# Trunk of an SSD layer, an HGRN layer and two MLPs

A Trainium2 kernel in Tile, and a series of changes to it. Each change is traced through the code, then its result is given.

The kernel sends 512 tokens through an SSD layer, an MLP, an HGRN layer and a second MLP; each phase opens its own SBUF pool with `begin`, and the large products run as three `float32r` matmuls on high and low parts (`mm3`). In the HGRN phase the generator `hcore` handles two heads, and each of its yields lets `fill` run steps of `background`, whose jobs `qf`, `vg` and `out0` cost 0.65 a step. Weights arrive by DMA in three `raw` slots (`lift`), are split into `whi` and `wlo` with six slots each (`feed`), and are handed out by `take`. `vg` keeps four `pj` banks open at once, and `py0`, `py1`, `pt` and `pm` need one each of the eight banks per partition that the Trainium skill gives (page PSUM), so `pj` has four slots. `tc.manual_schedule` keeps PE, Activation and DVE in written order, and a slot passes on when the accesses of its last tile are done.

## The inputs

The reference program's inputs, by name, type and shape:

~~~text
x: float32 [1, 512, 1024]
p: float32 [2, 1, 512, 256]
ssd_w_in: float32 [1, 1024, 5152]
ssd_conv_w: float32 [1, 4, 3072]
ssd_conv_b: float32 [1, 3072]
ssd_dt_bias: float32 [1, 32]
ssd_a_log: float32 [1, 32]
ssd_d: float32 [1, 32]
ssd_norm_w: float32 [1, 2048]
ssd_w_out: float32 [1, 2048, 1024]
hgrn_w_in: float32 [1, 1024, 4096]
hgrn_lower_bounds: float32 [1, 1024]
hgrn_norm_w: float32 [1, 128]
hgrn_w_out: float32 [1, 1024, 1024]
ln_g: float32 [2, 2, 1024]
ln_b: float32 [2, 2, 1024]
mlp_w1: float32 [2, 1024, 4096]
mlp_w2: float32 [2, 4096, 1024]
ple_w_proj: float32 [2, 256, 1024]
ple_w_gate: float32 [2, 1024, 1024]
~~~

## The kernel

This version passes the check below. Parts that the changes do not touch are left out, as marked.

~~~python
from contextlib import ExitStack
import numpy as np
import concourse.bass as bass
from concourse import mybir
from concourse._compat import with_exitstack
F32 = mybir.dt.float32
F32R = mybir.dt.float32r
U8 = mybir.dt.uint8
AF = mybir.ActivationFunctionType
ALU = mybir.AluOpType
PSUM = bass.MemoryType.PSUM
P = 128
T = 512
NCH = 4
D = 1024
DI = 2048
NG = 4
FF = 4096
PLE = 256
ALPHA = 4.0 ** 0.25
EPS = 1e-5
LEAD = 100
RAWS = 3
FIRST = 1000
SOON = 40
EARLY = 60
PERIODS = ("TTTTTTTT",) + 3 * ("TTQTQTQTQTQTQTQ",) + ("QQQQQQQ",)
SUMS = (60, 300, 300, 300)
JOBS = "q2 q3 v2 q4 q5 q6 q7 v3 o".split()
FILL = (2.94, 1.15, 1.35, 1.95, 2.22)
VALUE_SUMS = 60
STEPS = (2.0, 2.0, 1.4, 1.33)
AHEAD = 6.0
READY = 4
LAST = 0.78
CONSTS = dict(ident=P, triu=P, eps=1, convw=96, convb=24, dskip=16, snw=16, dtc=2, hlb=8, hnw=1)
@with_exitstack
def trunk(ctx: ExitStack, tc, a):
    nc = tc.nc
    pool = lambda name, bufs, **kw: ctx.enter_context(tc.tile_pool(name=name, bufs=bufs, **kw))
    cpool = pool("consts", 1)
    raws = pool("raws", RAWS)
    whip = pool("whip", 6)
    wlop = pool("wlop", 6)
    b8 = pool("b8", 9)
    accp = pool("accp", 1)
    w4 = pool("w4", 2)
# ... lines 48 to 54 left out
    def nm(s):
        uid[0] += 1
        return f"{s}_{uid[0]}"
    def mk(p, shape, tag, dt=F32, **kw):
        return p.tile(list(shape), dt, tag=tag, name=nm(tag), **kw)
    def f32(t):
        return t.bitcast(F32)
    two = dict(xs=2, sz=2, cv=2, cm=2, cbm=2)
    mlp = dict(r=8, blk=2, sg=2)
    bufs = dict(ssd=dict(two, ss=2), mlp0=mlp, hgrn=dict(two, xs=4, sz=4, cv=4, y=2, pv=2, btok=2, sc=2, scb=2, qd=2), mlp1=mlp)
    phase = []
    def begin(name):
        if phase:
            phase[1].__exit__(None, None, None)
            phase.clear()
        phase.append(tc.tile_pool(name=name, bufs=1, reuse_waits="tile"))
        phase.append(phase[0].__enter__())
        phase.reverse()
        phase.append(bufs[name])
    def tmp(tag, shape, dt=F32):
        return mk(phase[0], shape, tag, dt, bufs=phase[2].get(tag, 1))
    def bank(p, tag):
        return mk(p, [P, T], tag)
    def bc(ap, axis, n):
        v = ap.unsqueeze(axis)
        shape = list(v.shape)
        shape[axis] = n
        return v.to_broadcast(shape)
    def unit(src, lead=LEAD):
        n = src.shape[1]
        with tc.high_priority(offset=lead):
            raw = mk(raws, [P, 1024], "raw")
            nc.sync.dma_start(raw[:, :n], src)
        return split(raw[:, :n], lead)
    def split(f, lead=LEAD):
        n = f.shape[1]
        with tc.high_priority(offset=lead):
            hi = mk(whip, [P, 1024], "whi", F32R)
            nc.scalar.copy(hi[:, :n], f)
            lo = mk(wlop, [P, 1024], "wlo", F32R)
            nc.vector.tensor_sub(lo[:, :n], f, f32(hi[:, :n]))
        return hi, lo
    def mm3(out, sh, sl, mh, ml, start, stop, **kw):
        nc.tensor.matmul(out, sh, mh, start=start, stop=False, **kw)
        nc.tensor.matmul(out, sh, ml, start=False, stop=False, **kw)
        nc.tensor.matmul(out, sl, mh, start=False, stop=stop, **kw)
    class Split:
        def __init__(self, n):
            self.hi = [mk(b8, [P, 4, T], "b8", F32R) for _ in range((n + 3) // 4)]
            self.lo = [mk(b8, [P, 4, T], "b8", F32R) for _ in range((n + 3) // 4)]
        def h(self, k, sl=slice(0, T)):
            return self.hi[k // 4][:, k % 4, sl]
        def l(self, k, sl=slice(0, T)):
            return self.lo[k // 4][:, k % 4, sl]
    def project(src, xs, ps, m=P, tok=slice(0, T)):
        hi, lo = src
        for k in range(8):
            c = slice(k * m, (k + 1) * m)
            mm3(ps[:m, tok], hi[:, c], lo[:, c], xs.h(k, tok), xs.l(k, tok), k == 0, k == 7)
    nc.gpsimd.memset(mk(pad, [P, 16], "pad"), 0.0)
    begin("ssd")
    acc = mk(accp, [P, NCH, D], "acc")
    with tc.high_priority(offset=FIRST):
        idle = tmp("sq", [P, T])
        nc.vector.memset(idle, 0.0)
# ... lines 120 to 123 left out
    four = [(mk(whip, [P, 2, T], "whi", F32R), mk(wlop, [P, 2, T], "wlo", F32R)) for _ in range(4)]
    with tc.high_priority(offset=FIRST):
        slots = [acc[:, k, :].rearrange("p (a t) -> p a t", a=2) for k in range(4)]
        slots += [mk(w4, [P, 2, T], "ab"[k % 2]) for k in range(4)]
# ... lines 128 to 132 left out
        for k in range(8):
            hi, lo = (v[:, k % 2, :] for v in four[k // 2])
            (nc.scalar.copy if k else nc.vector.tensor_copy)(x_s.h(k), slots[k][:, 0, :])
            nc.vector.tensor_sub(x_s.l(k), slots[k][:, 0, :], f32(x_s.h(k)))
            for i in range(0, T, T if k else 256):
                cs = slice(i, i + (T if k else 256))
                nc.scalar.copy(hi[:, cs], slots[k][:, 1, cs])
                nc.vector.tensor_sub(lo[:, cs], slots[k][:, 1, cs], f32(hi[:, cs]))
    cst = mk(cpool, [P, sum(CONSTS.values())], "cst")
# ... lines 142 to 156 left out
    def ln_params(i):
        g = mk(w4, [P, D], "a")
        b = mk(w4, [P, D], "b")
        nc.sync.dma_start(g, a["ln"][2 * i : 2 * i + 1, :].to_broadcast([P, D]))
        nc.sync.dma_start(b, a["ln"][2 * i + 1 : 2 * i + 2, :].to_broadcast([P, D]))
        return g, b
    def layer_norm(i, c, gb, sums=None):
# ... lines 164 to 166 left out
        if sums is None:
# ... lines 168 to 170 left out
            nc.vector.bn_aggr(mv, st.rearrange("p a b -> p (a b)"))
            nc.scalar.activation(sd, mv[:, 1:2], AF.Sqrt, bias=eps)
        else:
            nc.vector.tensor_scalar(mv[:, 0:1], sums[:, c, 0:1], sums[:, c, 1:2], -1.0 / D, ALU.add, ALU.mult)
            sq = mk(sm, [P, 2], "lnsq")
            for h in range(2):
                nc.scalar.activation(
                    tmp("cbm" if i == 2 else "sg", [P, T]), src[:, h * 512 : (h + 1) * 512], AF.Square, bias=mv[:, 0:1], accum_out=sq[:, h : h + 1]
                )
            nc.vector.tensor_add(mv[:, 1:2], sq[:, 0:1], sq[:, 1:2])
            nc.scalar.activation(sd, mv[:, 1:2], AF.Sqrt, scale=1.0 / D, bias=eps)
        rs = mk(sm, [P, 1], "lnrs")
        nc.vector.reciprocal(rs, sd)
# ... lines 184 to 186 left out
    def transpose_split(src, dst, c):
        sl = slice(c * P, (c + 1) * P)
        for q in range(2):
# ... lines 190 to 194 left out
            h = dst.hi[q][:, :, sl]
            with tc.high_priority(offset=SOON):
                nc.scalar.copy(h, v)
                nc.vector.tensor_sub(dst.lo[q][:, :, sl], v, f32(h))
            yield
    def out_part(units, n, xs, c, h, first, scale, last=False, sums=None):
        sl = slice(c * P, (c + 1) * P)
        ps = bank(psj, "pj")
        for k in range(n):
            hi, lo = units[k // 2]
            ks = slice((k % 2) * 512, (k % 2 + 1) * 512)
            mm3(ps, xs.h(k, sl), xs.l(k, sl), hi[:, ks], lo[:, ks], k == 0, k == n - 1)
        d = acc[:, c, h * 512 : (h + 1) * 512]
        with tc.high_priority(offset=SOON if last else 0):
            if scale is not None:
                nc.vector.scalar_tensor_tensor(d, ps, scale[:, c : c + 1], d, ALU.mult, ALU.add)
            elif first:
                nc.vector.scalar_tensor_tensor(d, d, ALPHA, ps, ALU.mult, ALU.add)
            elif sums is not None:
                nc.vector.tensor_tensor_reduce(d, ps, d, 1.0, 0.0, ALU.add, ALU.add, sums[:, c, h : h + 1])
            else:
                nc.vector.tensor_add(d, ps, d)
    def out_project(w, xs, first, after=None, turned=None, sums=None, scale=None):
        if after is not None:
            units = [unit(w[i]) for i in range(4)]
            for c in range(NCH):
                for h in range(2):
                    out_part(units[2 * h : 2 * h + 2], 4, xs, c, h, first, scale, True, sums)
                after(c)
                for _ in turned(c):
                    pass
        else:
            for h in range(2):
                units = [unit(w[2 * h + i]) for i in range(2)]
                for c in range(NCH):
                    out_part(units, 4, xs, c, h, first, scale)
    def norm(i):
        gb = ln_params(i)
        h_s = Split(8)
        sums = mk(sm, [P, NCH, 2], "lnsum") if i else None
        def chunk(c):
            with tc.high_priority(offset=SOON if c < 2 or i % 2 == 0 else 0):
                layer_norm(i, c, gb, sums)
        return h_s, chunk, lambda c: transpose_split(acc[:, c, :], h_s, c), sums
    def half_blocks(blk, z0, z1, p):
        ks = slice(2 * p, 2 * p + 2)
        a11, a12, a21, a22 = z0[:, :, 256:], z1[:, :, 256:], z0[:, :, :256], z1[:, :, :256]
        def put(name, f):
            hi, lo = blk[name][:, 0, ks, :], blk[name][:, 1, ks, :]
            nc.scalar.copy(hi, f)
            nc.vector.tensor_sub(lo, f, f32(hi))
        put("a11", a11)
# ... lines 247 to 258 left out
        def load(i, u, src):
            t[i][u] = tmp("r", [P, 1024])
            nc.sync.dma_start(t[i][u], src)
# ... lines 262 to 317 left out
    def mlp_and_gate(layer, h_s, last):
# ... lines 319 to 369 left out
        def turn(h, c):
            sl = slice(c * P, (c + 1) * P)
            pt = bank(pst, "pt")
            for j in range(4):
                nc.tensor.transpose(pt[:, j * P : (j + 1) * P], acc[:, c, h * 512 + j * P : h * 512 + (j + 1) * P], ident)
            v = pt.rearrange("p (j t) -> p j t", j=4)
            hh = x_n.hi[h][:, :, sl]
            nc.scalar.copy(hh, v)
            nc.scalar.copy(rows[c // 2][:, h, :, c % 2 * P : (c % 2 + 1) * P], v)
            nc.vector.tensor_sub(x_n.lo[h][:, :, sl], v, f32(hh))
        pps = {}
        def proj(c, pu, chunk=None, cs=slice(0, T)):
            ps = pps[c] = bank(*((psj, "pj") if c > 1 and pps else (psy, "py%d" % (c % 2))))
            sl = slice(c * P, (c + 1) * P) if chunk is None else slice(chunk * P, (chunk + 1) * P)
            for k in range(2):
                ks = slice(k * 512 + cs.start, k * 512 + cs.stop)
                mm3(ps[:, cs], p_s[0][:, k, sl], p_s[1][:, k, sl], pu[0][:, ks], pu[1][:, ks], k == 0, k == 1)
# ... lines 387 to 425 left out
        return x_n, rows, late
    def values4(xs, rows, late):
        w = [[[a["whvg"][4 * j + 2 * i + u] for u in range(2)] for j in range(2)] for i in range(2)]
        t1, t2, t3, t4 = weight_sums(w, VALUE_SUMS, nc.vector)
        a11, a12, a21, a22 = (rows[i][:, j] for i in range(2) for j in range(2))
        res = [[mk(w4, [P, 2, T], "ab"[i]) for i in range(2)] for _ in range(2)]
        def put(f):
            t = mk(b8, [P, 2, 4, 256], "b8", F32R)
            nc.scalar.copy(t[:, 0], f)
            nc.vector.tensor_sub(t[:, 1], f, f32(t[:, 0]))
            return lambda k, c: tuple(t[:, i, k, c * P : (c + 1) * P] for i in range(2))
        def part(i, j):
            sl = lambda c: slice((2 * i + c) * P, (2 * i + c + 1) * P)
            return lambda k, c: (xs.h(4 * j + k, sl(c)), xs.l(4 * j + k, sl(c)))
        def product(x, us, banks, start, drain):
            for c in range(2):
                for k in range(4):
                    hi, lo = us[k // 2]
                    ks = slice(k % 2 * T, (k % 2 + 1) * T)
                    mm3(banks[c], *x(k, c), hi[:, ks], lo[:, ks], start and k == 0, k == 3, skip_group_check=True)
                with tc.high_priority(offset=SOON):
                    drain(c, banks[c])
        def first(i, j):
            return lambda c, ps: nc.scalar.copy(res[j][i][:, c], ps)
        def more(i, j):
            return lambda c, ps: nc.vector.tensor_add(res[j][i][:, c], ps, res[j][i][:, c])
# ... lines 452 to 518 left out
    nc.scalar.activation(ea, alog, AF.Exp)
    da = row("xs")
    nc.vector.tensor_scalar(da, dt, ea, -1.0, ALU.mult, ALU.mult)
    cs = row("y")
    nc.vector.tensor_tensor_scan(cs, ones, da, 0.0, ALU.mult, ALU.add)
    csd = a["csd"]
    for c in range(NCH):
        nc.sync.dma_start(csd[:, c * P : (c + 1) * P], cs[32 * c : 32 * c + 32])
    wt = row("sz")
    nc.scalar.activation(wt, cs, AF.Exp, scale=-1.0, bias=cs[:, P - 1 : P])
    nc.vector.tensor_mul(wt, wt, dt)
    def dt_tail():
        pt = bank(pst, "pt")
        for i, src in enumerate((dt, cs, wt)):
            nc.tensor.transpose(pt[:, i * P : (i + 1) * P], src, ident)
        t = mk(cpool, [P, 3, NCH, 32], "toks")
        nc.vector.tensor_copy(t, pt[:, : 3 * P].rearrange("p (i c h) -> p i c h", i=3, c=NCH))
        return t[:, 0], t[:, 2], t[:, 1]
    def conv_silu(ps, i, out):
        cv = tmp("cv", [P, T])
        nc.scalar.activation(cv, ps, AF.Identity, scale=convw[:, i, 3:4], bias=convb[:, i : i + 1])
        for k in range(3):
            d = 3 - k
            nc.vector.scalar_tensor_tensor(cv[:, d:], ps[:, : T - d], convw[:, i, k : k + 1], cv[:, d:], ALU.mult, ALU.add)
        nc.scalar.activation(out, cv, AF.Silu)
    wssd = a["wssd"]
    def projected(i):
        if i < 4:
            return first[i]
        ps = bank(psj, "pj")
        project(unit(wssd[i - 4]), x_s, ps)
        return ps
    def bc_group(g):
        bcm = []
        for which in range(2):
            ps = projected(10 * g + which)
            t = tmp(("bm", "cm")[which], [P, T])
            conv_silu(ps, 16 + 4 * which + g, t)
            bcm.append(t)
        return bcm
    def bc_prep(bcm):
# ... lines 560 to 563 left out
        btok = tmp("btok", [P, 3, P])
        nc.scalar.copy(btok, pt[:, : 3 * P].rearrange("p (c n) -> p c n", c=3))
        pc = bank(psy, "py0")
        for c in range(NCH):
# ... lines 568 to 575 left out
    def xz(j):
        ps = projected(10 * (j // 4) + 2 + 2 * (j % 4))
        xs = tmp("xs", [P, T])
        conv_silu(ps, j, xs)
        if j == 1:
            toks.extend(dt_tail())
        ps = projected(10 * (j // 4) + 3 + 2 * (j % 4))
        sz = tmp("sz", [P, T])
        nc.scalar.activation(sz, ps, AF.Silu)
        return xs, sz
    def core(j, xs, sz, y, toks, btok, cbm, cm, ss=None):
        dt_tok, w_tok, cs_tok = toks
        csb = mk(w4, [P, 2, T], "a")
        nc.sync.dma_start(csb, bass.AP(tensor=csd.tensor, offset=csd.offset + 2 * j * T, ap=[[0, P], [T, 2], [1, T]]))
        pt = bank(pst, "pt")
        for c in range(NCH):
            nc.tensor.transpose(pt[:, c * P : (c + 1) * P], xs[:, c * P : (c + 1) * P], ident)
        xdt = tmp("xdt", [P, 8, 64])
        v = pt.rearrange("p (c h q) -> p (c h) q", c=NCH, h=2)
# ... lines 595 to 635 left out
        for c in range(1, NCH):
# ... lines 637 to 642 left out
            )
        nc.vector.scalar_tensor_tensor(y, xs, dskip[:, j : j + 1], yd, ALU.mult, ALU.add)
        nc.vector.tensor_mul(ecs, yo[:, P:], ecs)
        nc.vector.tensor_add(y[:, P:], y[:, P:], ecs)
        nc.vector.tensor_mul(y, y, sz)
        return ri
    def sq_sum(y, ss):
        sq = tmp("ss" if ss is None else "sq", [P, T])
        nc.scalar.activation(sq, y, AF.Square)
        if ss is None:
            return sq
        nc.vector.tensor_add(ss, ss, sq)
        return ss
    def rms_group(ss):
        pr = bank(pst, "pt")
        for c in range(NCH):
            for r in range(0, P, 64):
                nc.tensor.matmul(
                    pr[r : r + 64, 64 * c : 64 * c + 64], ss[:, c * P + r : c * P + r + 64], ones_s, start=True, stop=True
                )
        ri = mk(sm, [P, NCH], "ri")
        nc.scalar.activation(ri, pr[:, : 64 * NCH].rearrange("p (c n) -> p c n", c=NCH)[:, :, 0], AF.Sqrt, bias=eps)
        nc.vector.reciprocal(ri, ri)
        return ri
    def ssd_out(g, s, ri, *after):
        out_project(a["wso"][4 * g : 4 * g + 4], s, False, *after, scale=ri)
    pend = None
    ys = None
# ... lines 671 to 673 left out
    for j in range(17):
        nbcm = bc_group(j // 4) if j % 4 == 0 and j < 16 else None
        cur = xz(j) if j < 16 else None
        if j == 4:
            nc.sync.dma_start(acc, a["x"])
            for c in range(NCH):
                nc.vector.tensor_scalar(acc[:, c, :], acc[:, c, :], ALPHA, None, ALU.mult)
        if pend is not None:
            i = j - 1
            if i % 4 == 0:
# ... lines 684 to 686 left out
            y = tmp("y", [P, T])
            due = bool(outs) and (i % 4 == 1 or i == 15) and i != 13
            ri = core(i, *pend, y, toks, *prep, outs[0][2] if due else None)
            w = snw[:, i : i + 1]
            nc.scalar.activation(ys.h(i % 4), y, AF.Copy, scale=w)
            nc.vector.scalar_tensor_tensor(ys.l(i % 4), y, w, f32(ys.h(i % 4)), ALU.mult, ALU.subtract)
            ss = sq_sum(y, ss)
            if i % 4 == 3:
                outs.append((i // 4, ys, ss))
            if due:
                ssd_out(*outs.pop(0)[:2], ri)
        if nbcm is not None:
            bcm = nbcm
        pend = cur
    h_s, *after = norm(0)
    g, s, ss = outs.pop(0)
    ssd_out(g, s, rms_group(ss), *after)
    begin("mlp0")
    x_s, rows, late = mlp_and_gate(0, h_s, False)
    made = {}
    with tc.manual_schedule(engines={mybir.EngineType.PE}):
        values4(x_s, rows, late)
    begin("hgrn")
    lmask = mk(cpool, [P, 8, 32], "lmask", U8)
    lmf = mk(raws, [P, 1024], "raw")[:, :256].rearrange("p (m l) -> p m l", m=8)
    nc.sync.dma_start(lmf, a["lmask"])
    nc.vector.tensor_copy(lmask, lmf)
    scs = [tmp("sc", [P, NCH, P]) for _ in range(2)]
    scbs = [tmp("scb", [P, NCH, 32]) for _ in range(2)]
    for t in scs + scbs:
        nc.gpsimd.memset(t, 0.0)
    lb0 = mk(cpool, [P, 8], "lb0")
    nc.vector.tensor_sub(lb0, hlb, hlb)
    nc.scalar.activation(lb0, lb0, AF.Exp)
    lbr = mk(cpool, [P, 8], "lbr")
    nc.vector.reciprocal(lbr, lb0)
    nc.vector.tensor_mul(lb0, lb0, lbr)
    lb = mk(cpool, [P, 8], "lb")
    nc.vector.tensor_sub(lb, lb0, lb0)
    lbc = mk(cpool, [P, 8], "lbc")
    nc.vector.tensor_scalar(lbc, lb, -1.0, 1.0, ALU.mult, ALU.add)
    sources = []
    raised, ready = [], []
    def lift():
        if sources:
            raw = mk(raws, [P, 1024], "raw")
            with tc.high_priority(offset=LEAD):
                nc.sync.dma_start(raw, sources.pop(0))
            raised.append(raw)
    def feed(n=1):
        while n and raised and len(ready) < READY:
            ready.append(split(raised.pop(0), 0))
            lift()
            n -= 1
    def take():
        if not ready:
            feed()
        return ready.pop(0)
    def vg(i):
        pss = {}
        units = []
        res = [mk(w4, [P, 2, T], "ab"[half]) for half in range(2)]
        for j, c in ((j, c) for j in range(4) for c in range(NCH)):
            if j == len(units):
                units.append(take())
            if j == 0:
                pss[c] = bank(psj, "pj")
            hi, lo = units[j]
            sl = slice(c * P, (c + 1) * P)
            for k in range(2):
                ks = slice(k * 512, (k + 1) * 512)
                x = x_s.h(2 * j + k, sl), x_s.l(2 * j + k, sl)
                mm3(pss[c], *x, hi[:, ks], lo[:, ks], j + k == 0, j == 3 and k == 1)
                yield 0.65
            if j == 3:
                nc.scalar.copy(res[c // 2][:, c % 2], pss[c])
        for r in res:
            nc.scalar.activation(r[:, :, 256:], r[:, :, 256:], AF.Silu)
        made["vg", i] = res
    def qf(h):
        ps = []
        for w in range(2):
            hi, lo = take()
            ps.append(bank(psj, "pj"))
            for k in range(8):
                c = slice(k * P, (k + 1) * P)
                mm3(ps[w], hi[:, c], lo[:, c], x_s.h(k), x_s.l(k), k == 0, k == 7)
                yield 0.65
            if w == 0:
                q = tmp("xs", [P, T])
                nc.scalar.copy(q, ps[0])
        f = tmp("sz", [P, T])
        nc.scalar.activation(f, ps[1], AF.Sigmoid)
        nc.scalar.activation(f, f, AF.Identity, scale=lbc[:, h : h + 1], bias=lb[:, h : h + 1])
        kk = tmp("cv", [P, T])
        nc.scalar.activation(kk, ps[1], AF.Sigmoid, scale=-1.0)
        nc.scalar.activation(kk, kk, AF.Copy, scale=lbc[:, h : h + 1])
        made["qf", h] = q, f, kk
    def out0():
        for h in range(2):
            units = [take() for i in range(2)]
            for c in range(NCH):
                sl = slice(c * P, (c + 1) * P)
                ps = bank(psj, "pj")
                for k in range(4):
                    hi, lo = units[k // 2]
                    ks = slice((k % 2) * 512, (k % 2 + 1) * 512)
                    mm3(ps, halves[0].h(k, sl), halves[0].l(k, sl), hi[:, ks], lo[:, ks], k == 0, k == 3)
                    yield 0.65
                d = acc[:, c, h * 512 : (h + 1) * 512]
                nc.vector.scalar_tensor_tensor(d, d, ALPHA, ps, ALU.mult, ALU.add)
    for job in ["q0", "q1"] + JOBS:
        name, n = {"v": ("whvg", 4), "q": ("whq", 2), "o": ("who", 4)}[job[0]]
        sources += [a[name][n * int(job[1:] or 0) + j] for j in range(n)]
    def background():
        yield from qf(0)
        yield from qf(1)
        for job in JOBS:
            yield from {"v": vg, "q": qf}[job[0]](int(job[1])) if job != "o" else out0()
    bg = background()
    credit = [0.0]
    def need(*key):
        while key not in made:
            next(bg)
        return made[key]
    def fill(n):
        credit[0] += n
        while credit[0] > 0:
            n = next(bg, None)
            if n is None:
                return
            credit[0] -= n
    def blocks32(t):
        return t.rearrange("p (b u) -> p b u", u=32)
    def distant(near, qd, tot, u):
        sv = qd.rearrange("p k (s f u) -> p k s f u", f=4, u=u)
        tv = tot.rearrange("p (k s f) -> p k s f", k=T // 32, f=4)
        v2 = near[:, :, 64:80].rearrange("p k (s t u) -> p k s t u", t=2, u=u)
        v3 = near[:, :, 80:].rearrange("p k (s u) -> p k s u", u=u)
        for t in range(2):
            nc.vector.tensor_mul(v2[:, :, :, t], sv[:, :, :, 2 + t], bc(tv[:, :, :, 1 + t], 3, u))
        nc.vector.tensor_mul(v3, v2[:, :, :, 1], bc(tv[:, :, :, 1], 3, u))
    def enter_heads(h0):
        R = range(2)
        q, f, kk = ([need("qf", h0 + r)[n] for r in R] for n in range(3))
        near = [tmp("qd", [P, T // 32, 88]) for r in R]
        qd = [t[:, :, 32:64] for t in near]
        for r in R:
            nc.vector.tensor_mul(qd[r], blocks32(q[r]), blocks32(f[r]))
            distant(near[r], qd[r], f[r], 1)
        for r in R:
            nc.scalar.copy(near[r][:, :, :32], blocks32(q[r]))
        made["core", h0] = q, f, kk, near, qd
    def hcore(h0, s, i0):
        R = range(2)
        q, f, kk, near, qd = made.pop(("core", h0))
        py = lambda r: bank(psy, "py%d" % r)
        tokens = lambda c, b: (slice(b, b + 32), slice(c * P + b, c * P + b + 32))
        tot = f
        tots = [tmp("y", [P, T]) for r in R]
        toff = 0
        wide = {0: 0, 2: 32}
        keep = lambda to, mask, pc: nc.vector.copy_predicated(to, bc(mask, 1, NCH), pc)
        byblock = lambda t: t.rearrange("p (c b u) -> p c b u", c=NCH, u=32)
        for m in range(5):
            half = 1 << m
            if m in wide:
                pcs = [py(r) for r in R]
            for r in R:
                if m not in wide and m < 4:
                    continue
                n = 88 - wide[m] if m in wide else 16
                for c in range(NCH):
                    for b in range(0, P, 32):
                        bs, ts = tokens(c, b)
                        if m in wide:
                            at, qs = n * c, near[r][:, ts.start // 32, wide[m] :]
                        else:
                            at, qs = 224 + n * c, qd[r][:, ts.start + 16 : ts.stop]
                        nc.tensor.matmul(pcs[r][bs, at : at + n], kk[r][:, ts], qs, start=True, stop=True)
            nb = T // (2 * half)
            nt = []
            for r in R:
                kv = kk[r].rearrange("p (b two u) -> p b two u", two=2, u=half)
                tv = tot[r].rearrange("p (b two) -> p b two", two=2)
                nc.vector.tensor_mul(kv[:, :, 0, :], kv[:, :, 0, :], bc(tv[:, :, 1], 2, half))
                if m < 4:
                    old = qd[r].rearrange("p k (s two u) -> p k s two u", two=2, u=half)
                    new = old if m < 3 else q[r].rearrange("p (k s two u) -> p k s two u", k=T // 32, two=2, u=half)
                    ta = tot[r].rearrange("p (k s two) -> p k s two", k=T // 32, two=2)[:, :, :, 0]
                    nc.vector.tensor_mul(new[:, :, :, 1], old[:, :, :, 1], bc(ta, 3, half))
                    if m == 3:
                        nc.scalar.copy(new[:, :, :, 0], old[:, :, :, 0])
                        qd[r] = q[r]
                else:
                    qv = qd[r].rearrange("p (b two u) -> p b two u", two=2, u=half)
                    nc.vector.tensor_mul(qv[:, :, 1, :], qv[:, :, 1, :], bc(tv[:, :, 0], 2, half))
                nt.append(tots[r][:, toff : toff + nb])
                nc.vector.tensor_mul(nt[r], tv[:, :, 0], tv[:, :, 1])
            toff += nb
            tot = nt
            if m == 4:
                far = [t.rearrange("p k l -> p (k l)")[:, : 96 * NCH].rearrange("p (c d u) -> p c d u", c=NCH, u=32) for t in near]
                for r in R:
                    qv, tv = byblock(qd[r]), tot[r].rearrange("p (c b) -> p c b", c=NCH)
                    nc.vector.tensor_mul(far[r][:, :, :2], qv[:, :, 2:], bc(tv[:, :, 1:3], 3, 32))
                    nc.vector.tensor_mul(far[r][:, :, 2], far[r][:, :, 1], bc(tv[:, :, 1], 2, 32))
            if m == 1:
                for r in R:
                    distant(near[r], qd[r], tot[r], 4)
            for r in R if m not in wide else ():
                sc, scb, pc = scs[r], scbs[r], pcs[r]
                if m < 4:
# ... lines 900 to 903 left out
                    if w == 0:
                        keep(scb, lmask[:, 0], pc[:, :, :32])
                    pc = pc[:, :, 32 - wide[w] :]
                    m0 = 1 + 3 * (w // 2)
                    keep(scb, lmask[:, m0], pc[:, :, :32])
                    sv = scb.rearrange("p c (s f u) -> p c s f u", f=4, u=u)
                    mv = lmask.rearrange("p m (s f u) -> p m s f u", f=4, u=u)
                    v2 = pc[:, :, 32:48].rearrange("p c (s t u) -> p c s t u", t=2, u=u)
                    for t in range(2):
                        keep(sv[:, :, :, 2 + t], mv[:, m0 + 1, :, 2 + t], v2[:, :, :, t])
                    keep(sv[:, :, :, 3], mv[:, m0 + 2, :, 3], pc[:, :, 48:].rearrange("p c (s u) -> p c s u", u=u))
                elif m == 4:
                    pc = pc[:, 224:288].rearrange("p (c l) -> p c l", c=NCH)
                    keep(scb[:, :, 16:], lmask[:, 7, 16:], pc)
                    for b in range(0, P, 32):
                        bs = slice(b, b + 32)
                        nc.scalar.copy(sc[bs, :, bs], scb[bs])
            if m not in wide:
                feed()
                yield FILL[0] * STEPS[m // 2]
        row = lambda k, odd: 32 * (3 - k if odd else k)
        first = lambda k: 288 + 128 * (k == 2)
        runs = [[(0, 0), (0, 2)], [(1, 0), (1, 2), (2, 1), (2, 3)], [(2, 0), (2, 2), (1, 1), (1, 3)], [(0, 1), (0, 3)]]
        runs = [[(k, c, b) for k, c in run for b in range(k + 1, 4)] for run in runs]
        for r in R:
            qv = byblock(qd[r])
            for group in zip(*runs):
                for k, c, b in group:
                    g, at, s0 = row(k, c % 2), first(k) + 32 * ((3 - k) * (c // 2) + b - k - 1), c * P + 32 * k
                    qs = qv[:, c, b] if b == k + 1 else far[r][:, c, 2 if k == 0 and b == 3 else b - 2]
                    nc.tensor.matmul(pcs[r][g : g + 32, at : at + 32], kk[r][:, s0 : s0 + 32], qs, start=True, stop=True)
        nt = []
        for r in R:
            kv, tv = byblock(kk[r]), tot[r].rearrange("p (c b) -> p c b", c=NCH)
            wv = tots[r][:, toff : toff + 2 * NCH].rearrange("p (c b) -> p c b", c=NCH)
            nt.append(tots[r][:, toff + 2 * NCH : toff + 3 * NCH])
            nc.vector.tensor_mul(wv[:, :, 1], tv[:, :, 2], tv[:, :, 3])
            nc.vector.tensor_mul(wv[:, :, 0], tv[:, :, 1], wv[:, :, 1])
            nc.vector.tensor_mul(kv[:, :, :2], kv[:, :, :2], bc(wv, 3, 32))
            nc.vector.tensor_mul(kv[:, :, 2], kv[:, :, 2], bc(tv[:, :, 3], 2, 32))
            nc.vector.tensor_mul(nt[r], tv[:, :, 0], wv[:, :, 0])
        heads = [t.rearrange("p (c b) -> p c b", c=NCH)[:, :, 0] for t in tot]
        tot = nt
        def settle(r):
            qv = byblock(qd[r])
            nc.vector.tensor_mul(qv[:, :, 1], qv[:, :, 1], bc(heads[r], 2, 32))
            nc.vector.tensor_mul(qv[:, :, 2:], far[r][:, :, 0::2], bc(bc(heads[r], 2, 2), 3, 32))
            for k in range(3):
                for odd in range(2):
                    g, n = row(k, odd), 96 - 32 * k
                    pc = pcs[r][g : g + 32, first(k) : first(k) + 2 * n].rearrange("p (c l) -> p c l", c=2)
                    nc.scalar.copy(scs[r][32 * k : 32 * k + 32, odd::2, 32 * (k + 1) :], pc)
        yield FILL[0] * STEPS[3]
        kt = []
        for r in R:
            pt = bank(pst, "pt")
            for c in range(3):
                nc.tensor.transpose(pt[:, c * P : (c + 1) * P], kk[r][:, c * P : (c + 1) * P], ident)
            kt.append(tmp("btok", [P, 3, P]))
            nc.scalar.copy(kt[r], pt[:, : 3 * P].rearrange("p (c k) -> p c k", c=3))
            settle(1 - r)
            if r:
                feed()
            yield FILL[1]
        res = need("vg", h0 // 2)
        v = lambda c, r: res[c // 2][:, c % 2, r * P : (r + 1) * P]
        sg = lambda c, r: res[c // 2][:, c % 2, 256 + r * P : 256 + (r + 1) * P]
        sv = []
        for r in R:
            pss = py(1) if r else bank(psm, "pm")
            for c in range(3):
                nc.tensor.matmul(pss[:, c * P : (c + 1) * P], kt[r][:, c, :], v(c, r), start=True, stop=True)
            sv.append(tmp("pv", [P, 3, P]))
            nc.scalar.copy(sv[r][:, 0], pss[:, 0:P])
            for c in range(1, 3):
                nc.vector.scalar_tensor_tensor(
                    sv[r][:, c], sv[r][:, c - 1], tot[r][:, c : c + 1], pss[:, c * P : (c + 1) * P], ALU.mult, ALU.add
                )
            yield FILL[2]
        if h0 < 6:
            enter_heads(h0 + 2)
        feed()
        os = []
        for r in R:
            po = py(r)
            for c in range(NCH):
                sl = slice(c * P, (c + 1) * P)
                nc.tensor.matmul(po[:, sl], scs[r][:, c, :], v(c, r), start=True, stop=c == 0)
                if c:
                    nc.tensor.matmul(po[:, sl], qd[r][:, sl], sv[r][:, c - 1, :], start=False, stop=True)
            ms = mk(sm, [P, NCH], "hms")
            o = tmp("cbm", [P, NCH, P])
            for c in range(NCH):
                nc.scalar.activation(o[:, c, :], po[:, c * P : (c + 1) * P], AF.Square, accum_out=ms[:, c : c + 1])
            nc.scalar.activation(ms, ms, AF.Sqrt, scale=1.0 / P, bias=eps)
            ri = mk(sm, [P, NCH], "hri")
            nc.vector.reciprocal(ri, ms)
            for c in range(NCH):
                nc.vector.scalar_tensor_tensor(
                    o[:, c, :], po[:, c * P : (c + 1) * P], ri[:, c : c + 1], sg(c, r), ALU.mult, ALU.mult
                )
            os.append(o)
            yield FILL[3]
        for r in R:
            pt = bank(pst, "pt")
            for c in range(NCH):
                nc.tensor.transpose(pt[:, c * P : (c + 1) * P], os[r][:, c, :], ident)
            nc.scalar.activation(s.h(i0 + r), pt, AF.Copy, scale=hnw[:, 0:1])
            nc.vector.scalar_tensor_tensor(s.l(i0 + r), pt, hnw[:, 0:1], f32(s.h(i0 + r)), ALU.mult, ALU.subtract)
            feed()
            yield FILL[4]
    halves = []
    with tc.manual_schedule(engines={mybir.EngineType.PE, mybir.EngineType.Activation, mybir.EngineType.DVE}):
        for _ in range(RAWS):
            lift()
        feed(3)
        for h in range(0, 8, 2):
            if h % 4 == 0:
                halves.append(Split(4))
            if h == 0:
                enter_heads(0)
                fill(AHEAD)
            scale = 1.0 if h < 6 else LAST
            for n in hcore(h, halves[-1], h % 4):
                fill(n * scale)
        for _ in bg:
            pass
    h_s, *after = norm(2)
    out_project(a["who"][4:8], halves[1], False, *after)
    begin("mlp1")
    mlp_and_gate(1, h_s, True)
    phase[1].__exit__(None, None, None)
def _levels():
    i = np.arange(P)
    out = np.zeros((P, 8, 32), np.float32)
    s, l = i[:, None] % 32, i[None, :32]
    out[:, 0, :] = s == l
    for n, u in ((1, 1), (4, 4)):
        for d in range(3):
            out[:, n + d, :] = (s // u == l // u - d - 1) & (s // (4 * u) == l // (4 * u))
    out[:, 7, :] = (s < 16) & (l >= 16)
    return out
def _tiles_m(w):
    k, m = w.shape
    return np.ascontiguousarray(w.reshape(k // P, P, m // P, P).transpose(2, 1, 0, 3)).reshape(m // P, P, k)
def _tiles_g(w):
    k = w.shape[0]
    v = w.reshape(k // 512, 2, 2, P, 2, 512).transpose(0, 4, 1, 3, 2, 5)
    return np.ascontiguousarray(v).reshape(k // 128, P, D)
def _tiles_h(w):
    k = w.shape[0]
    v = w.reshape(k // 256, 2, P, 2, 512).transpose(3, 0, 2, 1, 4)
    return np.ascontiguousarray(v).reshape(k // 128, P, D)
def _tiles_vg(wv, wg):
    v = np.stack([wv, wg]).reshape(2, 4, 2, P, 4, 256).transpose(4, 1, 3, 2, 0, 5)
    return np.ascontiguousarray(v).reshape(16, P, 1024)
def _cols(v):
    return np.ascontiguousarray(v.reshape(-1, P).T)
def _rows(v):
    return np.ascontiguousarray(v.reshape(-1, P, v.shape[1]).transpose(1, 0, 2))
def kernel(**inputs):
# ... lines 1065 to 1083 left out
    dtc = np.tile(np.stack([g["ssd_dt_bias"][0], g["ssd_a_log"][0]], axis=1), (4, 1))
# ... lines 1085 to 1118 left out
    for name, v in arrays.items():
        v = np.ascontiguousarray(v)
        feeds[f"in_{name}"] = v
        args[name] = nc.dram_tensor(f"in_{name}", v.shape, mybir.dt.from_np(v.dtype), kind="ExternalInput").ap()
    args["csd"] = nc.dram_tensor("csd", (32, T), F32).ap()
    args["out"] = nc.dram_tensor("out_0", (T, D), F32, kind="ExternalOutput").ap()
    with _tile.TileContext(nc) as tc:
        trunk(tc, args)
    r = _run(nc, [feeds], core_ids=[0])
    return r.results[0]["out_0"].reshape(1, T, D)
~~~

## The check

Each version is built for the chip and then run in the instruction-level simulator with its race detector on. The run must end, and the outputs must be finite and agree with the reference within bounds. A version can fail by a data race (a PSUM bank conflict among them), a semaphore race, a deadlock, NaN or inf, wrong values, a read of memory that it has not written, or a refusal by the build. The simulator fills memory that was never written with NaN and refuses most reads of bytes that still belong to an earlier tile. Tile gives a tile its slot at its first write; tiles of one tag take their slots in the order in which the code first writes them, while other ready work may be reordered; a deadlock over slots is found when the kernel is built.

## Change 1, to the kernel above

~~~diff
--- before.py
+++ after.py
@@ -833,12 +833,12 @@
         qd = [t[:, :, 32:64] for t in near]
         for r in R:
             nc.vector.tensor_mul(qd[r], blocks32(q[r]), blocks32(f[r]))
-            distant(near[r], qd[r], f[r], 1)
-        for r in R:
             nc.scalar.copy(near[r][:, :, :32], blocks32(q[r]))
         made["core", h0] = q, f, kk, near, qd
     def hcore(h0, s, i0):
         R = range(2)
+        if h0 == 0:
+            enter_heads(0)
         q, f, kk, near, qd = made.pop(("core", h0))
         py = lambda r: bank(psy, "py%d" % r)
         tokens = lambda c, b: (slice(b, b + 32), slice(c * P + b, c * P + b + 32))
~~~

The change drops the `distant(near[r], qd[r], f[r], 1)` call from `enter_heads`, merges its two loops, and has `hcore` call `enter_heads(0)` when `h0 == 0`, besides the call already in the driver loop. Two things are to be checked: whether a second pair of `near` tiles can take the two `qd` slots, and whether columns 64 to 87 of `near` are written before the `m == 0` matmuls read them.

The driver's `enter_heads(0)` writes a first pair of `near` tiles, with one `tensor_mul` and one `nc.scalar.copy` each. The call inside `hcore` finds the same keys, since `need` removes nothing, and rebinds `made["core", 0]`. That drops the only handle on the first pair, whose last accesses are its own four writes, so the second pair takes the two `qd` slots.

A `near` tile has 88 columns per block. `enter_heads` now writes columns 32 to 63 through `qd` and 0 to 31 through the copy. Columns 64 to 87 belong to `distant`, whose next call stands under `if m == 1:`. At `m == 0`, `wide[0]` is 0 and `n` is 88, so the matmul reads `near[r][:, ts.start // 32, wide[m] :]` with its last 24 columns unwritten. `begin("hgrn")` opened this pool in space that the `mlp0` pool gave up, and bytes that no `hgrn` tile has written can still belong to an `mlp0` tile, such as an `r` tile that `load` filled. The simulator refuses the read; a chip would take leftover bytes into the scores.

Verdict: it reads memory that it has not written, or goes out of bounds.

Result: the version read memory that it had not written, or went out of bounds.

~~~text
RuntimeError: Attempt to read data for sbuf tensor qd_1179_6911 (id: 925) accessed memory that's potentially conflicting with
  - r_1080_6385 (line 59, id: 839)
~~~

## Change 2, to the kernel above

~~~diff
--- before.py
+++ after.py
@@ -733,6 +733,10 @@
             with tc.high_priority(offset=LEAD):
                 nc.sync.dma_start(raw, sources.pop(0))
             raised.append(raw)
+    due = []
+    def flush():
+        while due:
+            due.pop(0)()
     def feed(n=1):
         while n and raised and len(ready) < READY:
             ready.append(split(raised.pop(0), 0))
@@ -750,6 +754,8 @@
             if j == len(units):
                 units.append(take())
             if j == 0:
+                if c == 2:
+                    flush()
                 pss[c] = bank(psj, "pj")
             hi, lo = units[j]
             sl = slice(c * P, (c + 1) * P)
@@ -760,9 +766,11 @@
                 yield 0.65
             if j == 3:
                 nc.scalar.copy(res[c // 2][:, c % 2], pss[c])
-        for r in res:
-            nc.scalar.activation(r[:, :, 256:], r[:, :, 256:], AF.Silu)
-        made["vg", i] = res
+        def finish():
+            for r in res:
+                nc.scalar.activation(r[:, :, 256:], r[:, :, 256:], AF.Silu)
+            made["vg", i] = res
+        due.append(finish)
     def qf(h):
         ps = []
         for w in range(2):
@@ -773,16 +781,20 @@
                 mm3(ps[w], hi[:, c], lo[:, c], x_s.h(k), x_s.l(k), k == 0, k == 7)
                 yield 0.65
             if w == 0:
+                flush()
                 q = tmp("xs", [P, T])
                 nc.scalar.copy(q, ps[0])
-        f = tmp("sz", [P, T])
-        nc.scalar.activation(f, ps[1], AF.Sigmoid)
-        nc.scalar.activation(f, f, AF.Identity, scale=lbc[:, h : h + 1], bias=lb[:, h : h + 1])
-        kk = tmp("cv", [P, T])
-        nc.scalar.activation(kk, ps[1], AF.Sigmoid, scale=-1.0)
-        nc.scalar.activation(kk, kk, AF.Copy, scale=lbc[:, h : h + 1])
-        made["qf", h] = q, f, kk
+        def finish():
+            f = tmp("sz", [P, T])
+            nc.scalar.activation(f, ps[1], AF.Sigmoid)
+            nc.scalar.activation(f, f, AF.Identity, scale=lbc[:, h : h + 1], bias=lb[:, h : h + 1])
+            kk = tmp("cv", [P, T])
+            nc.scalar.activation(kk, ps[1], AF.Sigmoid, scale=-1.0)
+            nc.scalar.activation(kk, kk, AF.Copy, scale=lbc[:, h : h + 1])
+            made["qf", h] = q, f, kk
+        due.append(finish)
     def out0():
+        flush()
         for h in range(2):
             units = [take() for i in range(2)]
             for c in range(NCH):
@@ -807,7 +819,10 @@
     credit = [0.0]
     def need(*key):
         while key not in made:
-            next(bg)
+            if due:
+                flush()
+            else:
+                next(bg)
         return made[key]
     def fill(n):
         credit[0] += n
@@ -919,6 +934,7 @@
                         bs = slice(b, b + 32)
                         nc.scalar.copy(sc[bs, :, bs], scb[bs])
             if m not in wide:
+                flush()
                 feed()
                 yield FILL[0] * STEPS[m // 2]
         row = lambda k, odd: 32 * (3 - k if odd else k)
@@ -953,6 +969,7 @@
                     g, n = row(k, odd), 96 - 32 * k
                     pc = pcs[r][g : g + 32, first(k) : first(k) + 2 * n].rearrange("p (c l) -> p c l", c=2)
                     nc.scalar.copy(scs[r][32 * k : 32 * k + 32, odd::2, 32 * (k + 1) :], pc)
+        feed()
         yield FILL[0] * STEPS[3]
         kt = []
         for r in R:
@@ -962,8 +979,6 @@
             kt.append(tmp("btok", [P, 3, P]))
             nc.scalar.copy(kt[r], pt[:, : 3 * P].rearrange("p (c k) -> p c k", c=3))
             settle(1 - r)
-            if r:
-                feed()
             yield FILL[1]
         res = need("vg", h0 // 2)
         v = lambda c, r: res[c // 2][:, c % 2, r * P : (r + 1) * P]
@@ -1010,6 +1025,8 @@
                 nc.tensor.transpose(pt[:, c * P : (c + 1) * P], os[r][:, c, :], ident)
             nc.scalar.activation(s.h(i0 + r), pt, AF.Copy, scale=hnw[:, 0:1])
             nc.vector.scalar_tensor_tensor(s.l(i0 + r), pt, hnw[:, 0:1], f32(s.h(i0 + r)), ALU.mult, ALU.subtract)
+            if r:
+                flush()
             feed()
             yield FILL[4]
     halves = []
@@ -1028,6 +1045,7 @@
                 fill(n * scale)
         for _ in bg:
             pass
+        flush()
     h_s, *after = norm(2)
     out_project(a["who"][4:8], halves[1], False, *after)
     begin("mlp1")
~~~

The change queues the closing activations of `vg` and `qf` as `finish` closures in `due`, runs them at chosen `flush` calls, and moves one `feed`. Two things are to be checked: whether each `finish` that reads `ps[1]` is traced before the matmul that reuses its `pj` bank, and whether every key that `need` waits for enters `made` before its values are used.

`qf` takes `ps[0]`, runs eight `mm3` groups, calls `flush()`, copies `ps[0]` into `q`, and only then takes `ps[1]`. Every job flushes once before it queues its own `finish`, so `due` holds one closure at most. At the flush of `qf` the older `ps[1]` and the new `ps[0]` fill two of four `pj` slots. In `vg` an older `ps[1]`, `pss[0]` and `pss[1]` make three, and `if c == 2:` flushes ahead of `pss[2]`, so four `pss` tiles find four slots. The `finish` of `vg` touches only `res`. `out0` flushes first and reads each `ps` directly. Each reader thus precedes the matmul that reuses its bank.

The background's keys are now set inside `finish`. While its key is missing, `need` flushes a non-empty `due` and otherwise calls `next(bg)`, which in time queues the closure. It returns only with the key present, and the activations that write `f`, `kk` and the Silu halves are traced ahead of the `made` line. The moved `feed` keeps the `READY` limit.

Verdict: it passes the check.

Result: the version passed the check.

## Change 3, on top of change 2

~~~diff
--- before.py
+++ after.py
@@ -26,7 +26,7 @@
 EARLY = 60
 PERIODS = ("TTTTTTTT",) + 3 * ("TTQTQTQTQTQTQTQ",) + ("QQQQQQQ",)
 SUMS = (60, 300, 300, 300)
-JOBS = "q2 q3 v2 q4 q5 q6 q7 v3 o".split()
+JOBS = "q2 q3 q4 q5 v2 q6 q7 v3 o".split()
 FILL = (2.94, 1.15, 1.35, 1.95, 2.22)
 VALUE_SUMS = 60
 STEPS = (2.0, 2.0, 1.4, 1.33)
@@ -726,7 +726,7 @@
     lbc = mk(cpool, [P, 8], "lbc")
     nc.vector.tensor_scalar(lbc, lb, -1.0, 1.0, ALU.mult, ALU.add)
     sources = []
-    raised, ready = [], []
+    raised, ready, cores = [], [], []
     def lift():
         if sources:
             raw = mk(raws, [P, 1024], "raw")
@@ -734,8 +734,8 @@
                 nc.sync.dma_start(raw, sources.pop(0))
             raised.append(raw)
     due = []
-    def flush():
-        while due:
+    def flush(n=0):
+        while len(due) > n:
             due.pop(0)()
     def feed(n=1):
         while n and raised and len(ready) < READY:
@@ -745,7 +745,10 @@
     def take():
         if not ready:
             feed()
-        return ready.pop(0)
+        u = ready.pop(0)
+        if not cores:
+            feed()
+        return u
     def vg(i):
         pss = {}
         units = []
@@ -772,6 +775,7 @@
             made["vg", i] = res
         due.append(finish)
     def qf(h):
+        flush(1)
         ps = []
         for w in range(2):
             hi, lo = take()
@@ -780,11 +784,9 @@
                 c = slice(k * P, (k + 1) * P)
                 mm3(ps[w], hi[:, c], lo[:, c], x_s.h(k), x_s.l(k), k == 0, k == 7)
                 yield 0.65
-            if w == 0:
-                flush()
-                q = tmp("xs", [P, T])
-                nc.scalar.copy(q, ps[0])
         def finish():
+            q = tmp("xs", [P, T])
+            nc.scalar.copy(q, ps[0])
             f = tmp("sz", [P, T])
             nc.scalar.activation(f, ps[1], AF.Sigmoid)
             nc.scalar.activation(f, f, AF.Identity, scale=lbc[:, h : h + 1], bias=lb[:, h : h + 1])
@@ -854,6 +856,7 @@
         made["core", h0] = q, f, kk, near, qd
     def hcore(h0, s, i0):
         R = range(2)
+        cores.append(h0)
         q, f, kk, near, qd = made.pop(("core", h0))
         py = lambda r: bank(psy, "py%d" % r)
         tokens = lambda c, b: (slice(b, b + 32), slice(c * P + b, c * P + b + 32))
@@ -969,6 +972,7 @@
                     g, n = row(k, odd), 96 - 32 * k
                     pc = pcs[r][g : g + 32, first(k) : first(k) + 2 * n].rearrange("p (c l) -> p c l", c=2)
                     nc.scalar.copy(scs[r][32 * k : 32 * k + 32, odd::2, 32 * (k + 1) :], pc)
+        flush()
         feed()
         yield FILL[0] * STEPS[3]
         kt = []
@@ -989,15 +993,17 @@
             for c in range(3):
                 nc.tensor.matmul(pss[:, c * P : (c + 1) * P], kt[r][:, c, :], v(c, r), start=True, stop=True)
             sv.append(tmp("pv", [P, 3, P]))
-            nc.scalar.copy(sv[r][:, 0], pss[:, 0:P])
+            carried = nc.scalar.copy(sv[r][:, 0], pss[:, 0:P])
             for c in range(1, 3):
                 nc.vector.scalar_tensor_tensor(
                     sv[r][:, c], sv[r][:, c - 1], tot[r][:, c : c + 1], pss[:, c * P : (c + 1) * P], ALU.mult, ALU.add
                 )
             yield FILL[2]
         if h0 < 6:
-            enter_heads(h0 + 2)
-        feed()
+            for r in R:
+                need("qf", h0 + 2 + r)
+            with tc.issue_after(carried.ins):
+                enter_heads(h0 + 2)
         os = []
         for r in R:
             po = py(r)
@@ -1033,7 +1039,7 @@
     with tc.manual_schedule(engines={mybir.EngineType.PE, mybir.EngineType.Activation, mybir.EngineType.DVE}):
         for _ in range(RAWS):
             lift()
-        feed(3)
+        feed(READY)
         for h in range(0, 8, 2):
             if h % 4 == 0:
                 halves.append(Split(4))
~~~

The change moves `v2` behind `q5`, defers the copy of `q` into `finish`, splits weights earlier, and puts `enter_heads` under `tc.issue_after`. Two things are to be checked: whether the `xs` slots of the first heads have had their last read traced before `finish` writes `q4` and `q5`, and whether `flush(1)` frees `pj` banks before the next `qf` or `vg` takes them.

Counted from `q2`, a `qf` has 16 steps and a `vg` 32. `enter_heads(0)` leaves the count at 1, `fill(AHEAD)` makes it 11, and the yields of `hcore(0)` bring it to 41 at `STEPS[3]` and 49 after the second `FILL[2]`. Step 49 queues the `finish` of `q4`, while `q0` to `q3` hold the four `xs` slots. `need` finds heads 2 and 3 in `made` and flushes nothing. The `po` matmuls of both heads, the last readers of `q0` and `q1` through `qd[r] = q[r]`, are traced before the next flush, `if r:` in the last loop. There `q4` is written; the `finish` of `q5` is queued at step 65, in `hcore(2)`.

`flush(1)` leaves at most one `finish` with two banks, and the new `qf` takes two, which is at most four of four. `v2` starts at 65 with only the `finish` of `q5` pending: two banks, `pss[0]` and `pss[1]` make four, and `c == 2` flushes. `v3` starts at 129 in `hcore(4)`, whose flush at `m == 1` has run `q6`'s, so the count repeats.

Verdict: it passes the check.

Result: the version passed the check.

## Change 4, on top of change 3

~~~diff
--- before.py
+++ after.py
@@ -993,17 +993,15 @@
             for c in range(3):
                 nc.tensor.matmul(pss[:, c * P : (c + 1) * P], kt[r][:, c, :], v(c, r), start=True, stop=True)
             sv.append(tmp("pv", [P, 3, P]))
-            carried = nc.scalar.copy(sv[r][:, 0], pss[:, 0:P])
+            nc.scalar.copy(sv[r][:, 0], pss[:, 0:P])
             for c in range(1, 3):
                 nc.vector.scalar_tensor_tensor(
                     sv[r][:, c], sv[r][:, c - 1], tot[r][:, c : c + 1], pss[:, c * P : (c + 1) * P], ALU.mult, ALU.add
                 )
             yield FILL[2]
         if h0 < 6:
-            for r in R:
-                need("qf", h0 + 2 + r)
-            with tc.issue_after(carried.ins):
-                enter_heads(h0 + 2)
+            enter_heads(h0 + 2)
+        feed()
         os = []
         for r in R:
             po = py(r)
~~~

The change calls `enter_heads(h0 + 2)` directly, without the preceding `need` calls or the `tc.issue_after` block, and puts a `feed()` after it. Two things are to be checked: whether `enter_heads` obtains `q`, `f` and `kk` and finds the `qd` slots released without the edge behind `carried`, and whether the added split finds free `raw`, `whi` and `wlo` slots.

`enter_heads` calls `need("qf", h0 + r)` for both heads itself. For `hcore(0)`, the `finish` of `q2` is flushed at `m == 3` and that of `q3` ahead of `yield FILL[0] * STEPS[3]`, so both keys are in `made`; a missing key would be flushed or produced inside `need`. The old `near` pair is last accessed through `far`, by the group matmuls and by `settle(1)` and `settle(0)`. All of these are traced ahead of the call, on PE and DVE, so both `qd` slots come free without waiting for anything later. The edge only put the two `near` copies behind `carried` on ACT, and the written order does the same.

`feed()` splits only while `len(ready) < READY`, so at most four units are ready after it. A `qf` or `vg` has one further unit in use and `out0` two, which makes at most six of six `whi` and `wlo` slots. For `raw`, `split` traces both reads of the oldest tile before `lift` asks for the next, so three slots serve.

Verdict: it passes the check.

Result: the version passed the check.

## Change 5, on top of change 2

~~~diff
--- before.py
+++ after.py
@@ -989,15 +989,17 @@
             for c in range(3):
                 nc.tensor.matmul(pss[:, c * P : (c + 1) * P], kt[r][:, c, :], v(c, r), start=True, stop=True)
             sv.append(tmp("pv", [P, 3, P]))
-            nc.scalar.copy(sv[r][:, 0], pss[:, 0:P])
+            carried = nc.scalar.copy(sv[r][:, 0], pss[:, 0:P])
             for c in range(1, 3):
                 nc.vector.scalar_tensor_tensor(
                     sv[r][:, c], sv[r][:, c - 1], tot[r][:, c : c + 1], pss[:, c * P : (c + 1) * P], ALU.mult, ALU.add
                 )
             yield FILL[2]
         if h0 < 6:
-            enter_heads(h0 + 2)
-        feed()
+            for r in R:
+                need("qf", h0 + 2 + r)
+            with tc.issue_after(carried.ins):
+                enter_heads(h0 + 2)
         os = []
         for r in R:
             po = py(r)
~~~

The change calls `need` for the next two heads, then runs `enter_heads` under `tc.issue_after(carried.ins)`, and drops the `feed()` that followed. Two things are to be checked: whether the edges from `carried` agree with the trace order and with what its copy itself waits for, and whether `take` can still supply split units in `JOBS` order with that `feed` gone.

`carried` ends as the copy of `r == 1`. It waits for the matmuls on `kt[1]` into `py(1)` and for a `pv` slot, whose last readers are `po` matmuls of the previous heads; none of that touches the new `near` tiles. The two `need` calls stand outside the block, so a pending `finish`, such as that of `q5` in `hcore(2)`, is traced there. Inside, `enter_heads` finds its keys, and its only ACT instructions are the two copies into `near[r][:, :, :32]`. They are written after `carried`, so both edges run from earlier to later and close no circle.

`sources` is filled from `["q0", "q1"] + JOBS`: eight `qf` jobs of two units, two `vg` of four and `out0` of four, 28 in all, the number that the jobs take. `raised` and `ready` are popped from the front, which keeps that order. Three lifts start the chain and each split lifts one more. `take` calls `feed` when `ready` is empty, so the dropped call changes when a unit is split, not whether it exists.

Verdict: it passes the check.

Result: the version passed the check.
